# A change to a kernel

A Trainium2 kernel in raw Bass. Each change is traced through the code before it is run; then its result is given, and at the end why.

## The inputs

From the reference program:

~~~python
D_MODEL = 1024
BATCH = 1
SEQ = 256
DEPTH = 2
DEC_BATCH = 1
DEC_SEQ = 2048
PAST_LEN = 128
GRID_W = 64
HEAD_DIM = 64
NORM_EPS = 1e-6
MLSTM_HEADS = 4
MLSTM_W = MLSTM_HEADS * HEAD_DIM
MLSTM_CHUNK = 128
CONV_K = 3
FGATE_BIAS = 3.0
GQA_Q_HEADS = 6
GQA_KV_HEADS = 2
GQA_W = GQA_Q_HEADS * HEAD_DIM
GQA_KV_W = GQA_KV_HEADS * HEAD_DIM
AXIS_DIM = HEAD_DIM // 2
ROPE_THETA = 10000.0
Q_BLOCK = 128
DIL_PATTERNS = ((128, 1), (512, 4), (2048, 16))
DIL_HEADS_PER_GROUP = 2
DIL_HEADS = DIL_HEADS_PER_GROUP * len(DIL_PATTERNS)
DIL_W = DIL_HEADS * HEAD_DIM
MIX_W = MLSTM_W + GQA_W + DIL_W
IN_SPLITS = (MLSTM_W, MLSTM_W, MLSTM_W, MLSTM_W, 4 * MLSTM_HEADS, MLSTM_W,
             GQA_W, GQA_KV_W, GQA_KV_W, GQA_W,
             DIL_W, DIL_W, DIL_W, DIL_W)
IN_COLS = sum(IN_SPLITS)
kernel_name = 'hybrid_mlstm_gqa_dilated_encoder'
F32 = jnp.float32
_drawn_inputs = setup_inputs
def setup_inputs(seed: int = 0) -> dict:
    key = jax.random.key(seed)
    ks = jax.random.split(key, 12)
    nrm = lambda k, s: jax.random.normal(k, s, dtype=F32)
    gate_mask = jnp.asarray(np.repeat(np.array([0.0, 1.0, 0.0, 1.0], np.float32), MLSTM_HEADS))
    return {
        'x_prompt': nrm(ks[0], (BATCH, SEQ, D_MODEL)),
        'x_sample': nrm(ks[1], (DEC_BATCH, DEC_SEQ, D_MODEL)),
        'norm_pre': 1.0 + 0.02 * nrm(ks[2], (DEPTH, D_MODEL)),
        'w_in': nrm(ks[3], (DEPTH, D_MODEL, IN_COLS)) * D_MODEL ** -0.5,
        'mlstm_gate_bias': FGATE_BIAS * gate_mask + 0.1 * nrm(ks[4], (DEPTH, 4 * MLSTM_HEADS)),
        'mlstm_conv_w': nrm(ks[5], (DEPTH, CONV_K, 2 * MLSTM_W)) * CONV_K ** -0.5,
        'mlstm_conv_b': 0.02 * nrm(ks[6], (DEPTH, 2 * MLSTM_W)),
        'mlstm_out_gain': 1.0 + 0.02 * nrm(ks[7], (DEPTH, MLSTM_W)),
        'gqa_q_norm': 1.0 + 0.02 * nrm(ks[8], (DEPTH, HEAD_DIM)),
        'gqa_k_norm': 1.0 + 0.02 * nrm(ks[9], (DEPTH, HEAD_DIM)),
        'w_out': nrm(ks[10], (DEPTH, MIX_W, D_MODEL)) * MIX_W ** -0.5,
        'norm_post': 1.0 + 0.02 * nrm(ks[11], (DEPTH, D_MODEL)),
    }
def setup_inputs(seed=0):
    import zlib
    import numpy as np
    out = dict(_drawn_inputs(seed))
    spreads = {}
    factors = {'gqa_q_norm': 8.0, 'gqa_k_norm': 8.0}
    for name, (base, spread) in spreads.items():
        noise = np.random.default_rng([zlib.crc32(name.encode()), seed]).standard_normal(out[name].shape)
        drawn = base * np.exp(spread * noise) if base else spread * noise
        out[name] = jnp.asarray(drawn.astype(out[name].dtype))
    for name, factor in factors.items():
        out[name] = (out[name] * factor).astype(out[name].dtype)
    return out
~~~

## The kernel

This version passes the check below. Parts that the changes do not touch are left out, as marked.

~~~python
from contextlib import ExitStack
import numpy as np
import concourse.bass as bass
from concourse import mybir
F32 = mybir.dt.float32
F32R = mybir.dt.float32r
ALU = mybir.AluOpType
ACT = mybir.ActivationFunctionType
AX = mybir.AxisListType
P = 128
D_MODEL = 1024
KT = D_MODEL // P
# ... lines 13 to 17 left out
HD = 64
EPS = 1e-6
DMA = 16
CT_MQ, CT_MK, CT_MV = 0, 2, 4
CT_Z, CT_MO = 6, 14
CT_GQ, CT_GK, CT_GV = 16, 19, 20
CT_GATES = 21
CT_DILATED = 22
NCT = 31
CHUNK = 384
NCH = TOK // CHUNK
GQ_HEADS, KV_HEADS = 6, 2
GQ_PER_KV = GQ_HEADS // KV_HEADS
QC = 512
NQC = DEC_SEQ // QC
DIL = ((128, 1), (512, 4), (2048, 16))
NG = len(DIL)
SIDE = 64
PADTOK = SIDE + TOK + SIDE
MH = 4
GR = MH * NT
# ... lines 39 to 41 left out
        self.engine, self.sem, self.base, self.n = engine, sem, base, 0
# ... lines 43 to 52 left out
    before = sum(STORES[s][u] for s in steps[:steps.index(step)])
# ... lines 54 to 75 left out
def at(i, n=1):
    return bass.ds(i, n)
def bc_free(ap, n):
    return ap.unsqueeze(2).to_broadcast([*ap.shape, n])
def rows_of(dram, row0, nrows, col0, ncols):
    return dram[at(row0, nrows), at(col0, ncols)]
KW = P + 2 * SIDE
# ... lines 83 to 88 left out
def zeroed_at(i):
    return NPRE + 2 + i // NZERO * 18 + i % NZERO if i < NG * NZERO else NPRE + 72 + i % NZERO
def zero_regions(k, zeros):
    def halves(planes):
        for e in range(2):
            rows = slice((1 - e) * HD, (2 - e) * HD)
            yield (planes[e, rows, :].rearrange("d (n t) -> d n t", t=SIDE),
                   zeros[rows, :].unsqueeze(1).to_broadcast([HD, TOK // SIDE, SIDE]))
# ... lines 97 to 103 stand in the diff
ORDER = ([CT_DILATED + NG * kind + g for g in range(NG) for kind in range(3)] + list(range(CT_Z, CT_Z + 5))
         + ROTATED + [CT_GATES] + SMOOTHED + [CT_MV, CT_MV + 1, CT_GV] + list(range(CT_Z + 5, CT_Z + 10)))
NDIL = 3 * NG
DL_FIRST = 26
GATES_AT = ORDER.index(CT_GATES) * NCH + NCH + 3
ML_AT = 158
LEAD_AT = ML_AT + NT + 1
MAX_AT = LEAD_AT + 4
# ... lines 112 to 123 left out
def is_stored(s):
    return s >= NDIL * NCH and ORDER[s // NCH] not in ROTATED + SMOOTHED + TURNED
# ... lines 126 to 133 left out
def turned_raw(s):
    n = chunk_of(TURNED, s)
    return n if n is not None and ORDER[s // NCH] not in SMOOTHED else None
def turned_late(s):
    n = chunk_of(TURNED, s)
    return n if n is not None and ORDER[s // NCH] in SMOOTHED else None
def project(k, L, gate_cols, decay, zeros, ident, cols):
    nc = k.nc
    NBLK = NG * NT
    NL, NX, NTR, NML = 3, 4, 3, 3
    W = HD + 1
    NSTEP = 2 * NT
    PER = NT // NCH
    NSLOT = NCT * NCH
    NROT, NSM, NTURN = len(ROTATED) * NCH, len(SMOOTHED) * NCH, TM * NCH
    with ExitStack() as ctx:
        h_lo = sbuf(k, ctx, "h_lo", [P, KT, TOK], F32R)
        with ExitStack() as room:
            qk, mb = ([sbuf(k, room, f"ml_{x}{u}", z) for u in range(NML)] for x, z in (("qk", [P, 6, P]), ("mb", [P, MH, P])))
            kw, causal = (sbuf(k, room, "ml_" + x, z) for x, z in (("kw", [P, MH, HD]), ("causal", [P, 2, P])))
            ml_kv = [sbuf(k, room, f"ml_kv{u}", [P, 2 * MH, W]) for u in range(NML)]
            state, nd, ml_den = (pair(k, room, "ml_" + x, z) for x, z in (
                ("state", [P, 2, 2 * W]), ("nd", [P, MH, W]), ("den", [P, MH])))
# ... lines 157 to 176 left out
        with ExitStack() as rows_room:
            rows = [sbuf(k, rows_room, f"pn_x{u}", [P, D_MODEL]) for u in range(NX)]
# ... lines 179 to 200 left out
        ps_s = [psum(k, ctx, f"dl_ps_s{u}", [P, 2, KW]) for u in range(2)]
# ... lines 202 to 204 left out
        ps_i, ps_n, ps_c = [ps_o, ps_t[0][:].rearrange("p i c -> p (i c)")], ps_v[:].rearrange("p i c -> p (i c)"), ps_t[1][:].rearrange("p i c -> p (i c)")
# ... lines 206 to 221 left out
        loaded = [k.sem(f"dl_loaded{i}") for i in range(NL)]
# ... lines 223 to 233 left out
        y_stored = [k.sem(f"sm_stored{i}") for i in range(4)]
# ... lines 235 to 238 left out
        NA, NV = 14, 32
# ... lines 240 to 247 left out
        def blocks(s):
            j = s - DL_FIRST
            return [i if 0 <= i < NBLK else None for i in (j + 2, j + 1, j)]
# ... lines 251 to 254 left out
        def dilation(pos):
            ct = ORDER[pos] - CT_DILATED
            return divmod(ct, NG) if ct >= 0 else None
# ... lines 258 to 270 left out
        def raw(s):
            return ring[:, tokens(s)]
        def tokens(s):
            return slice(s % NCH * CHUNK, (s % NCH + 1) * CHUNK)
        def row_tokens(t):
            return slice(t * P, (t + 1) * P)
        def of_two(total, u):
            return len(range(u, total, 2))
        def past_transfers(engine, sems, total, each, n):
            if n > 0:
# ... lines 281 to 287 stand in the diff
        def past_first_room(engine):
            engine.wait_ge(stored[0], stored_before(NDIL + 1))
            past(engine, out_ok, NBLK, NBLK)
            for u in range(2):
                engine.wait_ge(dl_stored[u], (L + 1) * (NBLK // 2) * DMA)
        def past_second_room(engine):
            past(engine, lo_ok, NROT, NROT)
            for u in range(2):
                past_transfers(engine, rot_stored, NROT, 1, NROT - u)
        def past_third_room(engine):
            past(engine, tt_turned, NTURN, 2 * NCH)
            for i in range(4):
                engine.wait_ge(y_stored[i], y_stored_value(NSM - 4 + i))
# ... lines 301 to 306 left out
        def past_mlstm(engine):
            past(engine, mm_ok, NSTEP, NSTEP)
# ... lines 309 to 312 left out
        def past_ml_loaded(engine, m):
            past(engine, ml_loaded[m % NML], NSTEP // NML * 3 * DMA, (m // NML + 1) * 3 * DMA)
        def ml_beside(s):
            n = s - ML_AT
            return [m for m in (2 * n, 2 * n + 1) if -2 <= m < NSTEP]
        def gate(which, d, c):
            t = gate_cols[:, d * 4 + which, :].rearrange("p (h c) -> p h c", c=NT)
            return t[:, :, at(c)].rearrange("p h x -> p (h x)")
        def heads(ps):
            return ps[:, 0:MH * W].rearrange("p (h e) -> p h e", e=W)
# ... lines 323 to 327 left out
        def _(sp):
# ... lines 329 to 331 left out
            def load_rows(t):
                past(sp, h_turned, NT, t - NX + 1)
                sp.dma_start(rows[t % NX][:], k.a["y" if L else "x_all"][row_tokens(t), :]).then_inc(x_in[t % NX], DMA)
# ... lines 335 to 341 left out
            def store_columns(pos):
# ... lines 343 to 351 left out
                else:
                    for h in range(2):
                        rows = slice(h * HD, (h + 1) * HD)
                        sp.dma_start(k.a["dil_q"][g, h, rows], stage[u][rows, :]).then_inc(stored[u], DMA)
            def store_chunk(s):
# ... lines 357 to 361 left out
                sp.dma_start(k.a["proj"][ORDER[s // NCH]][:, tokens(s)], raw(s)).then_inc(stored[s % 2], DMA)
            def load_block(j):
# ... lines 364 to 373 left out
                sp.dma_start(q[i][:], k.a["dil_q"][g][:, :, n * P:(n + 1) * P].rearrange("h p t -> p h t")).then_inc(loaded[i], DMA)
                sp.dma_start(kv[i][:], k.a["dil_kv"][g][:, :, n * P:n * P + KW].rearrange("c p t -> p c t")).then_inc(loaded[i], DMA)
                sp.dma_start(dist[i][:], k.a["dil_dist"][g, n]).then_inc(loaded[i], DMA)
            def store_block(j):
                past(sp, out_ok, NBLK, j + 1)
                sp.dma_start(k.a["dil_out"][j // NT, (j % NT) * P:(j % NT + 1) * P, :],
                             out[j % 2][:].rearrange("p h e -> p (h e)")).then_inc(dl_stored[j % 2], DMA)
            def load_gates():
# ... lines 382 to 387 left out
                for d in range(2):
                    for t, r in ((gi, 0), (gf, MH)):
                        rows = k.a["proj"][CT_GATES, d * 2 * MH + r:d * 2 * MH + r + MH, :]
                        sp.dma_start(t[d][:], rows.rearrange("h (c l) -> (h c) l", l=P)).then_inc(g_in, DMA)
# ... lines 392 to 395 left out
            def load_ends():
                sp.wait_ge(hop, (L * 8 + 2) * DMA)
                for d in range(2):
                    sp.dma_start(m_in[d][:], k.a["gate_ends"][d].rearrange("(h c) x -> h c x", h=MH)).then_inc(hop, DMA)
            def store_stabilisers():
                sp.wait_ge(sv, L * NV + NV2)
                for d in range(2):
                    sp.dma_start(k.a["gate_m"][d].rearrange("(h c) -> h c", h=MH), m_out[d][:]).then_inc(hop, DMA)
# ... lines 404 to 412 left out
            def load_decays():
                sp.wait_ge(g_out, (L * 8 + 4) * DMA)
                for d in range(2):
                    for half in range(2):
                        dec_e = k.a["gate_dec"][d].rearrange("(r e c) -> e r c", e=2, c=NT)[half]
                        sp.dma_start(decay[half * HD:(half + 1) * HD, d], dec_e.partition_broadcast(HD)).then_inc(g_out, DMA)
            def load_trig(r, s):
# ... lines 420 to 423 left out
                sp.dma_start(trig[r % 2][:], k.a["trig"][:, :, tokens(s)].rearrange("x p t -> p x t")).then_inc(trig_in[r % 2], DMA)
            def swap_halves(r, s):
                past_evicted(sp, s)
                past(sp, add_ok, NROT, r - 1)
                for i in range(2):
                    sp.dma_start(swapped[r % 2][i:P:2, :], ring[1 - i:P:2, tokens(s)]).then_inc(sw_in[r % 2], DMA)
            def store_rotated(r, s):
                j = ORDER[s // NCH] - CT_GQ
                past(sp, lo_ok, NROT, r + 1)
                sp.dma_start(k.a["gqk"][:, j][:, :, tokens(s)].rearrange("x p t -> p x t"), parts[r % 2][:].bitcast(F32)
                             ).then_inc(rot_stored[r % 2], DMA)
# ... lines 435 to 446 stand in the diff
                past(sp, tt_ok, NTURN, n + 1)
                sp.dma_start(k.a["tokmaj"][tokens(s), col * P:(col + 1) * P].rearrange("(n p) c -> p n c", p=P),
                             t_out[n % 2][:]).then_inc(t_stored[n % 2], DMA)
            def load_step(m):
                (d, c), u = step(m), m % NML
                if m == 0:
                    past_fourth_room(sp)
# ... lines 454 to 456 left out
                past(sp, mm_ok, NSTEP, m - NML + 1)
                sp.dma_start(qk[u][:], k.a["mqk"][:, :, row_tokens(c)].rearrange("c p t -> p c t")).then_inc(ml_loaded[u], DMA)
                sp.dma_start(ml_kv[u][:, :, 0:HD],
                             k.a["tokmaj"][row_tokens(c), 0:2 * MH * HD].rearrange("t (h e) -> t h e", e=HD)).then_inc(ml_loaded[u], DMA)
                M_rows = k.a["gate_M"][d].rearrange("(h c) l -> c h l", c=NT)[at(c)].rearrange("c h l -> (c h) l")
                sp.dma_start(mb[u][:], M_rows.partition_broadcast(P)).then_inc(ml_loaded[u], DMA)
            def store_step(m):
                d, c = step(m)
                past(sp, h_out_ok, NSTEP, m + 1)
# ... lines 466 to 497 left out
            for s in range(NPRE, NSLOT + 1):
# ... lines 499 to 518 left out
                for m in ml_beside(s):
                    if 0 <= m - 1:
                        store_step(m - 1)
                    if 0 <= m < NSTEP - NML:
                        load_step(m + NML)
                if s == ML_AT + NT:
                    store_step(NSTEP - 1)
# ... lines 526 to 529 left out
                if chunk_of(ROTATED, s - 2) is not None:
                    load_trig(chunk_of(ROTATED, s - 2), s - 2)
                    swap_halves(chunk_of(ROTATED, s - 2), s - 2)
                if chunk_of(ROTATED, s - 6) is not None:
                    store_rotated(chunk_of(ROTATED, s - 6), s - 6)
                if chunk_of(SMOOTHED, s - 5) is not None:
                    store_smooth(chunk_of(SMOOTHED, s - 5), s - 5)
                late = turned_late(s - 6) if chunk_of(SMOOTHED, s - 6) is not None else None
                if late is not None:
                    store_turned(late, s - 6)
                if turned_raw(s - 3) is not None:
                    store_turned(turned_raw(s - 3), s - 3)
            for u in range(2):
                sp.wait_ge(stored[u], stored_value(L, "project", u, STORES["project"][u]))
                sp.wait_ge(dl_stored[u], (L + 1) * (NBLK // 2) * DMA)
                past_transfers(sp, rot_stored, NROT, 1, NROT - u)
                past_transfers(sp, t_stored, NTURN, 1, NTURN - u)
            for u in range(4):
                sp.wait_ge(y_stored[u], y_stored_value(NSM - 4 + u))
# ... lines 549 to 557 left out
        def _(pe):
            def chunk(s, rows_=range(KT)):
                pos, c = place(s)
                u, tok = pos % 2, slice(c * CHUNK, (c + 1) * CHUNK)
# ... lines 562 to 567 left out
                for t in rows_:
                    for i, (wt, ht) in enumerate(((w_hi, h_hi), (w_hi, h_lo), (w_lo, h_hi))):
                        mm = pe.matmul(acc[s % 2][:, 0:CHUNK], wt[u][:, t, :], ht[:, t, tok],
                                       start=(t == 0 and i == 0), stop=(t == KT - 1 and i == 2))
                if KT - 1 in rows_:
                    mm.then_inc(done, 1)
            def turn_rows(t):
                past(pe, h_ok, NT, t + 1)
                past(pe, hlo_ok, NT, t - NTR + 1)
                for j in range(KT):
                    mm = pe.transpose(tr[t % NTR][:, j, :], rows[t % NX][:, j * P:(j + 1) * P], ident)
                mm.then_inc(h_turned, 1)
            def score(j):
                u, i = j % 2, j % NL
                pe.wait_ge(loaded[i], (L * (NBLK // NL) + j // NL + 1) * 3 * DMA)
                past(pe, bias_ok, NBLK, j - 1)
                for h in range(2):
                    mm = pe.matmul(ps_s[u][:, h, :], q[i][:, h, :], kv[i][:, 0, :], start=True, stop=True)
                mm.then_inc(s_ok, 1)
            def turn_values(j):
                past(pe, vc_ok, NBLK, j)
                for t in new_values(j):
                    mm = pe.transpose(ps_v[:, t, :], kv[j % NL][:, 1, t * P:(t + 1) * P], ident)
                mm.then_inc(vt_ok, 1)
            def turn(j):
                u = j % 2
                past(pe, p_ok, NBLK, j + 1)
                past(pe, pt_ok, NBLK, j - 1)
                for h in range(2):
                    for t in range(2):
                        mm = pe.transpose(ps_t[u][:, h * 2 + t, :], sb_[u][:, h, t * P:(t + 1) * P], ident)
                mm.then_inc(turned, 1)
            def weigh(j):
                u = j % 2
                past(pe, pt_ok, NBLK, j + 1)
                past(pe, vc_ok, NBLK, j + 1)
                past(pe, out_ok, NBLK, j)
                for h in range(2):
                    for t in range(2):
                        mm = pe.matmul(ps_o[:, h * HD:(h + 1) * HD], pt[:, h * 2 + t, :],
                                       v_t[:, place_of_values(j, t), h * HD:(h + 1) * HD], start=(t == 0), stop=(t == 1))
                mm.then_inc(pv_ok, 1)
            def turn_gates():
                past(pe, sv, NV, NV)
                for d in range(2):
                    for i, t in enumerate((a_, wi, em, kws)):
                        mm = pe.transpose(ps_g[d][:, i, 0:GR], t[d][:], ident[0:GR, 0:GR])
                    mm.then_inc(g_turned, 1)
            def sum_squares(r):
                if r == 0:
                    past(pe, fill_ok, NFILL, NFILL)
                    past(pe, bias_ok, NBLK, NBLK)
                past(pe, sq_ok, NROT, r + 1)
                past(pe, lnss_ok, NROT, r - 1)
                bank = ps_s[r % 2][:].rearrange("p h t -> p (h t)")[:, 0:CHUNK]
                pe.matmul(bank, blk[:], sq[r % 2][:], start=True, stop=True).then_inc(ss_ok, 1)
            def turn_chunk(n, source):
                if n == 0:
                    past(pe, pt_ok, NBLK, NBLK)
                past(pe, tt_ok, NTURN, n - 1)
                for i in range(CHUNK // P):
                    mm = pe.transpose(ps_t[n % 2][:, i, :], source[:, i * P:(i + 1) * P], ident)
                mm.then_inc(tt_turned, 1)
            def ml_scores(m):
                u = m % NML
                if m == 0:
# ... lines 634 to 642 stand in the diff
                if m == 0:
# ... lines 644 to 651 stand in the diff
                for pr in range(2):
                    both_ = slice(pr * 2, pr * 2 + 2)
                    mm = pe.matmul(ps_c[:, pr * 2 * W:(pr + 1) * 2 * W], kw[:, both_, :].rearrange("p e f -> p (e f)"),
                                   ml_kv[u][:, MH + pr * 2:MH + pr * 2 + 2, :].rearrange("p e f -> p (e f)"),
                                   start=True, stop=True)
                mm.then_inc(inc_ok, 1)
                past(pe, at_ok, NSTEP, m + 1)
                past(pe, nd_ok, NSTEP, m)
                for h in range(MH):
                    mm = pe.matmul(ps_n[:, h * W:(h + 1) * W], mb[u][:, h, :], ml_kv[u][:, MH + h, :], start=True, stop=True)
                mm.then_inc(mm_ok, 1)
            def max_product(m):
                if m == 0:
                    pe.wait_ge(kv_in, (L + 1) * 2 * DMA)
                    pe.wait_ge(q_in, (L * GQ_HEADS + 1) * 3 * DMA)
                    past(pe, at_ok, NSTEP, NSTEP)
                past(pe, max_read, NMAX, m - 1)
                pe.matmul(ps_s[m % 2][:].rearrange("p h t -> p (h t)"), q_hi2[:, m // 4 * P:(m // 4 + 1) * P],
                          k_both[:, SEQ + m % 4 * QC:SEQ + (m % 4 + 1) * QC], start=True, stop=True).then_inc(max_done, 1)
            def max_rows():
                past(pe, nmax_ga, NITEM, 1)
                for q_ in range(4):
                    mm = pe.matmul(ps_s[0][:].rearrange("p h t -> p (h t)")[0:2, q_ * P:(q_ + 1) * P], k_nmax[0][:, q_, :],
                                   ident_r[:], start=True, stop=True)
                mm.then_inc(row_done, 1)
# ... lines 677 to 679 left out
                more = list(range(PER * c + PER, min(PER * c + 2 * PER, NT)))
                for t in more[:1]:
                    turn_rows(t)
                chunk(2 * c)
                for t in more[1:]:
                    turn_rows(t)
                chunk(2 * c + 1)
            for s in range(NPRE, NSLOT):
# ... lines 688 to 705 stand in the diff
                    max_product(m)
                if s == MAX_AT + NMAX0 // MAXES:
                    max_rows()
                if chunk_of(ROTATED, s - 3) is not None:
                    sum_squares(chunk_of(ROTATED, s - 3))
                if turned_raw(s - 2) is not None:
                    past_evicted(pe, s - 2)
                    turn_chunk(turned_raw(s - 2), raw(s - 2))
                if turned_late(s - 5) is not None:
                    v = chunk_of(SMOOTHED, s - 5)
                    past(pe, smooth_ok, NSM, v + 1)
                    turn_chunk(turned_late(s - 5), y[v % 4])
        def past_chunk(engine, s):
            if is_stored(s):
                past_stored(engine, s)
            r, v, n = chunk_of(ROTATED, s), chunk_of(SMOOTHED, s), turned_raw(s)
            if r is not None:
# ... lines 723 to 725 left out
            if v is not None:
                past(engine, conv_ok, NSM, v + (2 if s % NCH + 1 < NCH else 1))
            if n is not None:
# ... lines 729 to 752 left out
        def _(act):
# ... lines 754 to 760 left out
            def root_mean_square(t):
                u, st = t % NX, Steps(act, stats, (L * NT + t) * 2)
                act.wait_ge(x_in[u], (L * len(range(u, NT, NX)) + t // NX + 1) * DMA)
                st.mark(nc.scalar.activation(h_lo[:, :, row_tokens(t)], rows[u][:].rearrange("p (j c) -> p j c", c=P), ACT.Square,
# ... lines 765 to 780 left out
            def copy_values(j):
                past(act, vt_ok, NBLK, j + 1)
                past(act, pv_ok, NBLK, j - 1)
# ... lines 784 to 786 left out
            def copy_turned(j):
                u = j % 2
                past(act, p_ok, NBLK, j + 1)
                past(act, lse_ok, NBLK, j - 1)
                nc.scalar.activation(lnd[u][:], den[u][:, 0:2], ACT.Ln).then_inc(ln_ok, 1)
                past(act, turned, NBLK, j + 1)
                past(act, pv_ok, NBLK, j)
# ... lines 794 to 827 left out
            def root(r):
                past(act, ss_ok, NROT, r + 1)
                past(act, lo_ok, NROT, r - 1)
                bank = ps_s[r % 2][:].rearrange("p h t -> p (h t)")[:, 0:CHUNK]
# ... lines 832 to 835 left out
                past(act, sum_ok, NROT, r + 1)
                past_transfers(act, rot_stored, NROT, 1, r - 1)
                nc.scalar.copy(parts[r % 2][:, 0, :], rs[r % 2][:]).then_inc(hi_ok, 1)
            def middle_tap(v, s):
                ct = ORDER[s // NCH]
                if v == 0:
                    act.wait_ge(const_in, consts_value(L, "project"))
                    past_second_room(act)
# ... lines 844 to 850 stand in the diff
                t = e[v % 2]
                past(act, conv_ok, NSM, v + 1)
                past(act, smooth_ok, NSM, v - 1)
                nc.scalar.activation(t[:], y[v % 4][:], ACT.Abs).then_inc(log_ok, 1)
                past(act, log_ok, NSM * 3, v * 3 + 1)
                nc.scalar.activation(t[:], t[:], ACT.Exp, scale=-1.0).then_inc(log_ok, 1)
                past(act, log_ok, NSM * 3, v * 3 + 2)
                nc.scalar.activation(t[:], t[:], ACT.Ln, bias=cols["one"]).then_inc(log_ok, 1)
# ... lines 859 to 861 left out
            def ml_weights(m):
                (d, c), u = step(m), m % NML
                past(act, arg_ok, NSTEP, m + 1)
                for h in range(MH):
                    ins = nc.scalar.activation(mb[u][:, h, :], mb[u][:, h, :], ACT.Exp, bias=gate_cols[:, d * 4, at(c + h * NT)])
# ... lines 867 to 873 left out
            def row():
                past(act, row_done, NITEM, 1)
                past(act, ga_fill_v, NFILLV_GA, 4)
                nc.scalar.copy(q_lom[HD:HD + 1, :], ps_s[0][:].rearrange("p h t -> p (h t)")[0:1, :]).then_inc(row_ok, 1)
# ... lines 878 to 882 left out
            act.dma_start(pre_gain[:], k.a["gain_pre"][at(L), :].partition_broadcast(P)).then_inc(gain_in, DMA)
# ... lines 884 to 903 left out
            for s in range(NPRE, NSLOT):
# ... lines 905 to 909 left out
                scored, turning, _ = blocks(s)
                if turning is not None:
# ... lines 912 to 943 left out
        def _(dve):
# ... lines 945 to 951 left out
            def scale_rows(t):
                u = t % NX
                past(dve, rstd_ok, NT, t + 1)
                nc.vector.scalar_tensor_tensor(out=rows[u][:], in0=rows[u][:], scalar=stat[u][:, 2:3], in1=pre_gain[:],
                                               op0=ALU.mult, op1=ALU.mult).then_inc(h_ok, 1)
# ... lines 957 to 972 left out
            def denominators(j):
                u = j % 2
                past(dve, ln_ok, NBLK, j + 1)
                past(dve, out_ok, NBLK, j - 1)
                nc.vector.reciprocal(den[u][:, 2:4], den[u][:, 0:2]).then_inc(chain, 1)
                past(dve, dl_stored[u], NBLK // 2 * DMA, j // 2 * DMA)
                lse = out[u][:, :, HD:HD + 1].rearrange("p h x -> p (h x)")
                nc.vector.tensor_tensor(lse, lnd[u][:], nmax[u][:], ALU.subtract).then_inc(lse_ok, 1)
            def output(j):
                u = j % 2
                past(dve, pv_ok, NBLK, j + 1)
                past(dve, lse_ok, NBLK, j + 1)
                past(dve, chain, NBLK, j + 1)
                nc.vector.tensor_tensor(out[u][:, :, 0:HD], ps_o[:, 0:2 * HD].rearrange("p (h e) -> p h e", e=HD),
                                        bc_free(den[u][:, 2:4], HD), ALU.mult).then_inc(out_ok, 1)
            def gate_sums():
# ... lines 989 to 1001 left out
                for d in range(2):
                    st.mark(nc.vector.tensor_tensor_scan(flow(b, d), flow(mn, d), zero[:], 0.0, ALU.add, ALU.add))
                st.join()
                for d in range(2):
                    st.mark(nc.vector.scalar_tensor_tensor(out=a_[d][:], in0=gi[d][:], scalar=bias[:, 2 * d:2 * d + 1],
                                                           in1=b[d][:], op0=ALU.add, op1=ALU.subtract))
# ... lines 1008 to 1014 left out
            def gate_stabilisers():
                st = gates
                dve.wait_ge(hop, (L * 8 + 4) * DMA)
                def run(d, out_, in_):
                    st.mark(nc.vector.tensor_tensor_scan(m_out[d][:, out_], m_in[d][:, in_, 0], m_in[d][:, in_, 1], 0.0,
                                                         ALU.max, ALU.add))
                run(0, slice(1, NTP), slice(0, NTP - 1))
                run(0, slice(NTP + 1, NT), slice(NTP, NT - 1))
                run(1, slice(0, NTP - 1), slice(1, NTP))
                run(1, slice(NT - 2, NTP - 1, -1), slice(NT - 1, NTP, -1))
# ... lines 1025 to 1027 left out
            def gate_maxima():
                st = gates
                dve.wait_ge(hop, (L + 1) * 8 * DMA)
                for d in range(2):
                    st.mark(nc.vector.tensor_tensor_scan(flow(M, d), flow(a_, d), zero[:], m_col[d][:, 0:1], ALU.max, ALU.add))
                st.join()
                for d in range(2):
                    st.mark(nc.vector.tensor_tensor(bm[d][:], b[d][:], M[d][:], ALU.add))
                    st.mark(nc.vector.tensor_scalar(n_end[d][:, 0:1], ends_of(M, d), -1.0, None, ALU.mult))
                for d in range(2):
                    st.mark(nc.vector.tensor_scalar(n_end[d][:, 1:2], ends_of(M, d), -1.0, None, ALU.mult))
            def gate_carries():
                st = gates
                dve.wait_ge(sa, L * NA + NA)
                for d in range(2):
                    st.mark(nc.vector.tensor_scalar(wi[d][:], wi[d][:], carries[:, d:d + 1], None, ALU.mult))
                    st.mark(nc.vector.tensor_scalar(dec[d][:], dec[d][:], carries[:, d:d + 1], None, ALU.mult))
                assert st.n == NV3, st.n
            def ml_start():
                past_fourth_room(dve)
                for d in range(2):
                    nc.vector.memset(state[d][:], 0.0).then_inc(ml_fill, 1)
                for u in range(NML):
                    nc.vector.memset(ml_kv[u][:, MH:, HD:W], 1.0).then_inc(ml_fill, 1)
                past(dve, ml_fill, 2 + NML, 2 + NML)
            def weigh_scores(m):
                u = m % NML
                past(dve, ml_w_ok, NSTEP, m + 1)
                past(dve, ml_s_ok, NSTEP, m + 1)
                nc.vector.tensor_tensor(mb[u][:], mb[u][:], ps_s[m % 2][:].rearrange("p h (x t) -> p (h x) t", t=P),
                                        ALU.mult).then_inc(at_ok, 1)
            def ml_outputs(m):
                d, c = step(m)
                st = Steps(dve, ml_chain, (L * NSTEP + m) * 4)
# ... lines 1062 to 1072 stand in the diff
                past(dve, nd_ok, NSTEP, m + 1)
                dcol = nd[d][:, :, HD:W].rearrange("p h x -> p (h x)")
                st.mark(nc.vector.scalar_tensor_tensor(out=ml_den[d][:], in0=dcol, scalar=-1.0, in1=dcol,
                                                       op0=ALU.mult, op1=ALU.max))
                st.join()
                st.mark(nc.vector.tensor_tensor(ml_den[d][:], ml_den[d][:], gate(2, d, c), ALU.max))
                st.join()
                st.mark(nc.vector.reciprocal(ml_den[d][:], ml_den[d][:]))
                st.join()
                nc.vector.tensor_tensor(nd[d][:, :, 0:HD], nd[d][:, :, 0:HD], bc_free(ml_den[d][:], HD), ALU.mult).then_inc(h_out_ok, 1)
# ... lines 1083 to 1089 left out
            def maximum(m):
                past(dve, max_done, NMAX, m + 1)
                nc.vector.tensor_reduce(mx[0][:, m // 4, m % 4:m % 4 + 1], ps_s[m % 2][:].rearrange("p h t -> p (h t)"), AX.X,
# ... lines 1093 to 1096 left out
            def scale_gains():
                dve.wait_ge(const_in, consts_value(L, "project"))
                for t in (gain, gain_sw):
                    nc.vector.tensor_tensor(t[:], t[:], scale[:], ALU.mult).then_inc(fill_ok, 1)
                past(dve, fill_ok, NFILL, NFILL)
            def rotate(r, s):
# ... lines 1103 to 1108 left out
                nc.vector.scalar_tensor_tensor(out=t1[u][:], in0=raw(s), scalar=gain[:, j:j + 1], in1=trig[u][:, 0, :],
                                               op0=ALU.mult, op1=ALU.mult).then_inc(t1_ok, 1)
                past(dve, t1_ok, NROT, r + 1)
                past(dve, x_ok, NROT, r + 1)
                nc.vector.scalar_tensor_tensor(out=t1[u][:], in0=swapped[u][:], scalar=gain_sw[:, j:j + 1], in1=t1[u][:],
                                               op0=ALU.mult, op1=ALU.add).then_inc(add_ok, 1)
            def normalise(r):
# ... lines 1116 to 1118 left out
                nc.vector.tensor_tensor(rs[u][:], t1[u][:], rs[u][:], ALU.mult).then_inc(sum_ok, 1)
# ... lines 1120 to 1123 left out
            def outer_taps(v, s):
                ct, t = ORDER[s // NCH], y[v % 4]
# ... lines 1126 to 1133 left out
                for i, (f, g, s0, s1) in enumerate(spans):
                    f = max(f, s0 + 1)
                    ins = nc.vector.scalar_tensor_tensor(out=t[:, f - a:g - a], in0=x[:, f - 1:g - 1], scalar=par[:, ct, 0:1],
                                                         in1=t[:, f - a:g - a], op0=ALU.mult, op1=ALU.add)
                st.mark(ins)
                st.join()
                for i, (f, g, s0, s1) in enumerate(spans):
                    g = min(g, s1 - 1)
                    ins = nc.vector.scalar_tensor_tensor(out=t[:, f - a:g - a], in0=x[:, f + 1:g + 1], scalar=par[:, ct, 2:3],
                                                         in1=t[:, f - a:g - a], op0=ALU.mult, op1=ALU.add)
# ... lines 1144 to 1148 left out
            def gated(v, s):
                ct = ORDER[s // NCH]
                past(dve, sig_ok, NSM, v + 1)
                nc.vector.scalar_tensor_tensor(out=y[v % 4][:], in0=y[v % 4][:], scalar=sm_scale[:, ct:ct + 1], in1=e[v % 2][:],
                                               op0=ALU.mult, op1=ALU.mult).then_inc(smooth_ok, 1)
# ... lines 1154 to 1172 left out
            evict(dve, copy, NPRE - 1, ev_dve)
            for s in range(NPRE, NSLOT):
                for new in range(3, NCT):
                    if s == split_slot(new):
                        split(new)
                if s == NPRE + 1:
                    scale_gains()
                for half in range(2):
# ... lines 1181 to 1197 stand in the diff
                    ml_start()
                if s == LEAD_AT:
                    fill_queries()
                for m in maxes_beside(s):
                    maximum(m)
                if chunk_of(ROTATED, s - 5) is not None:
                    low_part(chunk_of(ROTATED, s - 5))
                if chunk_of(ROTATED, s - 4) is not None:
                    normalise(chunk_of(ROTATED, s - 4))
                if chunk_of(ROTATED, s - 3) is not None:
                    rotate(chunk_of(ROTATED, s - 3), s - 3)
                if chunk_of(SMOOTHED, s - 4) is not None:
                    gated(chunk_of(SMOOTHED, s - 4), s - 4)
                if chunk_of(SMOOTHED, s - 2) is not None:
                    outer_taps(chunk_of(SMOOTHED, s - 2), s - 2)
                if chunk_of(SMOOTHED, s - 3) is not None:
                    log_sigmoid(chunk_of(SMOOTHED, s - 3))
        @block.gpsimd
        def _(pool):
            def sine_part(r):
# ... lines 1218 to 1220 left out
                nc.gpsimd.tensor_tensor(swapped[u][:], swapped[u][:], trig[u][:, 1, :], ALU.mult).then_inc(x_ok, 1)
            def mask(m):
                d, u = m % 2, m % NML
                past_ml_loaded(pool, m)
                nc.gpsimd.tensor_tensor(mb[u][:], causal[:, d, :].unsqueeze(1).to_broadcast([P, MH, P]), mb[u][:],
                                        ALU.subtract).then_inc(arg_ok, 1)
            def weigh_keys(m):
                (d, c), u = step(m), m % NML
                past_ml_loaded(pool, m)
                past(pool, inc_ok, NSTEP, m)
                nc.gpsimd.tensor_tensor(kw[:], ml_kv[u][:, 0:MH, 0:HD], bc_free(gate(3, d, c), HD), ALU.mult).then_inc(kw_ok, 1)
# ... lines 1232 to 1236 left out
            for m in range(1, NSTEP + 1):
                if m < NSTEP:
# ... lines 1239 to 1242 left out
NZ = 8
def finish_buffers(k, ctx):
    b = {}
    b["z"] = [sbuf(k, ctx, f"fi_z{v}", [P, NZ + 2, P]) for v in range(3)]
    b["hm"] = [sbuf(k, ctx, "fi_hm0", [P, 2, MH, HD])]
    b["eo"] = sbuf(k, ctx, "fi_eo", [P, MH, HD])
# ... lines 1249 to 1252 left out
    b["hm"] += [sbuf(k, ctx, f"fi_hm{v}", [P, 2, MH, HD]) for v in (1, 2)]
    b["dl"] = [sbuf(k, ctx, f"fi_dl{v}", [P, NG, 2, HD + 1]) for v in range(3)]
    b["gq"] = [sbuf(k, ctx, "fi_gq0", [P, 3, P])]
    b["hsq"] = sbuf(k, ctx, "fi_hsq", [P, MH, HD])
    b["hst"] = sbuf(k, ctx, "fi_hst", [P, 3, MH])
# ... lines 1258 to 1275 left out
def finish(k, L, ident, cols, w_hi, w_lo, buffers, banks, past_gqo):
    nc = k.nc
    NV = 4
# ... lines 1279 to 1283 left out
    loaded = [k.sem(f"fi_loaded{v}") for v in range(NV)]
# ... lines 1285 to 1308 left out
    def sync(sp):
        def loads(c):
# ... lines 1311 to 1315 left out
            for g, (_, dil) in enumerate(DIL):
                seq = k.a["dil_out"][g][s0:s1, :].rearrange("(r j) e -> j r e", r=dil)
                sp.dma_start(dl[v][:, g].rearrange("p h e -> p (h e)"), seq[at((c * P - s0) // dil, P // dil)]).then_inc(s, DMA)
# ... lines 1319 to 1323 left out
        def load_gains(part):
            if part == 0:
                sp.dma_start(mgain[:], k.a["gain_mlstm"][at(L)].rearrange("a p c -> p (a c)")).then_inc(const_in, DMA)
            else:
                sp.dma_start(gpost[:], k.a["gain_post"][at(L), :].partition_broadcast(P)).then_inc(const_in, DMA)
# ... lines 1329 to 1340 left out
    def gpsimd(pool):
        def add_directions(c):
            v = c % NV
            pool.wait_ge(loaded[v], loaded_value(c))
            nc.gpsimd.tensor_tensor(hm[v][:, 0], hm[v][:, 0], hm[v][:, 1], ALU.add).then_inc(hs_ok, 1)
# ... lines 1346 to 1351 left out
        def mix_gq(c):
# ... lines 1353 to 1356 left out
            nc.gpsimd.tensor_tensor(mix[:, 2:5, :], gq[v][:], z[v][:, 2:5, :], ALU.mult).then_inc(gqz_ok, 1)
        def residual(c):
# ... lines 1359 to 1362 left out
            nc.gpsimd.tensor_tensor(xo[u][:], x[u][:], y[:], ALU.add).then_inc(x_ok, 1)
# ... lines 1364 to 1372 left out
    def scalar(act):
        def log_part(c, steps=(0, 1, 2)):
            t, v = e[c % 2], c % NV
            st = Steps(act, sig_chain, number(c) * 2 + steps[0])
            if 0 in steps:
                act.wait_ge(loaded[v], loaded_value(c))
# ... lines 1379 to 1422 left out
    def vector(dve):
        def squares(c):
# ... lines 1425 to 1436 left out
            nc.vector.tensor_reduce(hst[:, 0, :], hsq[:], AX.X, ALU.add).then_inc(hss_ok, 1)
            return st
        def normalise(c, st):
# ... lines 1440 to 1451 left out
            nc.vector.tensor_tensor(hm[v][:, 0], eo[:], bc_free(hst[:, 2, :], HD), ALU.mult).then_inc(hn_ok, 1)
        def gate_mixed(c, st):
# ... lines 1454 to 1462 left out
            nc.vector.tensor_tensor(mix[:, 5:8, :], ps_d[:, 0:3, :], z[v][:, 5:8, :], ALU.mult).then_inc(mix_ok, 1)
# ... lines 1464 to 1467 left out
        def scale_rows(c):
# ... lines 1469 to 1471 left out
            nc.vector.scalar_tensor_tensor(out=y[:], in0=ps_y[c % 2][:], scalar=yst[:, 2:3], in1=gpost[:],
                                           op0=ALU.mult, op1=ALU.mult).then_inc(yn_ok, 1)
# ... lines 1474 to 1491 left out
    def tensor(pe):
        def turn_o(c):
            past(pe, sig_ok, c + 1)
            for j in range(2):
                mm = pe.transpose(ps_o[:, j * P:(j + 1) * P], e[c % 2][:, NZ + j, :], ident)
            mm.then_inc(o_ok, 1)
        def turn_heads(c):
# ... lines 1499 to 1502 left out
            for g in range(NG):
                mm = pe.transpose(ps_d[:, g, :], od[:, g].rearrange("p h e -> p (h e)"), ident)
            mm.then_inc(turned, 1)
        def multiply(c, half):
# ... lines 1507 to 1512 left out
            for t in range(KT):
                mm = pe.matmul(ps_y[u][:, cols_], m_lo[u][:, t, :], w_hi[:, t, cols_], start=False, stop=(t == KT - 1))
# ... lines 1515 to 1526 left out
def attend_gqa(k, L, lead, ident, cols, zeros, w_hi, w_lo):
# ... lines 1528 to 1530 left out
    with ExitStack() as ctx:
# ... lines 1532 to 1556 left out
        ps_s = [psum(k, ctx, f"ga_ps_s{r}", [P, QC]) for r in range(2)]
# ... lines 1558 to 1565 left out
        (scored, phi_ok, exped, plo_pool, plo_dve, pv_done, max_done, max_read, nmax_ok, row_done, row_ok, rden_ok, o_ok) = (
            k.sem("ga_" + s) for s in ("scored", "phi_ok", "exped", "plo_pool", "plo_dve", "pv_done", "max_done",
# ... lines 1568 to 1624 left out
        def _(sp):
# ... lines 1626 to 1633 left out
            def load_w(i):
                t, half = w_half(i)
                past(sp, wlo_ok, WEIGHTS, NCT + i - 1)
                sp.dma_start(w_raw[(NCT + i) % 2][:], k.a["w_out"][L, t][:, half]).then_inc(w_in[(NCT + i) % 2], DMA)
# ... lines 1638 to 1685 left out
        def _(pe):
# ... lines 1687 to 1697 left out
            def max_rows(o):
                past(pe, nmax_ok, NI, o + 1)
                for q in range(width(o) // P):
                    mm = pe.matmul(ps_m[0:2, q * P:(q + 1) * P], nmax[o % 2][:, q, :], ident_r[:], start=True, stop=True)
                mm.then_inc(row_done, 1)
            def scores(f):
# ... lines 1704 to 1710 left out
                pe.matmul(ps_s[f % 2][:, 0:w], k_one[g][:, tile], q_lom[c][:, 0:w], start=False, stop=True).then_inc(scored, 1)
            def weigh(f):
                o, kt = TILES[f]
                g, u, w, r = ITEMS[o][0] // GQ_PER_KV, bank(o), width(o), f % 4
                first, last = f == FIRST[o], f + 1 == FIRST[o + 1]
                if first:
                    past(pe, o_ok, NI, before_in_bank(o))
                past(pe, phi_ok, NTILE, f + 1)
                pe.matmul(ps_o[u][:, 0:w], v_hi[g][:, key_tile(f), :], p_hi[r][:, 0:w], start=first, stop=False)
                pe.matmul(ps_o[u][:, 0:w], v_lo[g][:, key_tile(f), :], p_hi[r][:, 0:w], start=False, stop=False)
                low_ready(pe, f)
                pe.matmul(ps_o[u][:, 0:w], v_hi[g][:, key_tile(f), :], p_lo[r][:, 0:w], start=False, stop=last).then_inc(pv_done, 1)
# ... lines 1723 to 1755 left out
        def _(act):
            def exp_tile(f):
# ... lines 1758 to 1760 left out
                nc.scalar.activation(p_hi[r][:, 0:w], ps_s[f % 2][:, 0:w], ACT.Exp).then_inc(phi_ok, 1)
                low_ready(act, f - 2)
                nc.scalar.activation(prob[f % 2][:, 0:w], ps_s[f % 2][:, 0:w], ACT.Exp).then_inc(exped, 1)
# ... lines 1764 to 1785 left out
            for f in range(NTILE):
# ... lines 1787 to 1803 left out
                if f in SPLIT_AT:
                    i = SPLIT_AT.index(f)
                    t, half = w_half(i)
                    act.wait_ge(w_in[(NCT + i) % 2], weights_value(L, NCT + i))
                    nc.scalar.copy(w_hi[:, t, half], w_raw[(NCT + i) % 2][:]).then_inc(whi_ok, 1)
# ... lines 1809 to 1828 left out
        def _(pool):
            add_directions, gate, mix_gq, slot = gpsimd(pool)
            for f in range(NTILE):
                if not by_dve(f):
                    low_half(pool, nc.gpsimd, f, plo_pool)
                elif f - 4 in SPLIT_AT:
                    i = SPLIT_AT.index(f - 4)
                    t, half = w_half(i)
# ... lines 1837 to 1850 left out
        def _(dve):
# ... lines 1852 to 1871 left out
            def output(o):
                u, w = bank(o), width(o)
                divided.join()
                before = len([j for j in range(o) if bank(j) == u])
                if before:
                    dve.wait_ge(stored[u], stored_from(u, before))
                nc.vector.tensor_tensor(o_t[u][:, 0:w], ps_o[u][0:HD, 0:w], rden[u][:, 0:w], ALU.mult).then_inc(o_ok, 1)
# ... lines 1879 to 1916 left out
def constants():
    c = {"ident": np.eye(P, dtype=np.float32)}
    half = HD // 2
# ... lines 1920 to 1950 left out
def encoder(nc, arrays):
    with ExitStack() as ctx:
# ... lines 1953 to 1970 left out
        decay = sbuf(k, ctx, "decay", [P, 2, 2, NT])
# ... lines 1972 to 1992 left out
        for L in range(DEPTH):
# ... lines 1994 to 1999 left out
def laid_out(inputs):
# ... lines 2001 to 2007 left out
    halves = np.arange(HD).reshape(2, HD // 2).T.reshape(-1)
# ... lines 2009 to 2014 left out
    qk = np.stack([np.tile(f["gqa_q_norm"][:, halves], (1, 2))] * 3 + [np.tile(f["gqa_k_norm"][:, halves], (1, 2))], axis=-1)
# ... lines 2016 to 2036 left out
~~~

## The check

Each version is built for the chip and then run in the instruction-level simulator with its race detector on. The run must end, and the outputs must be finite and agree with the reference within bounds. A version can fail by a data race, a semaphore race, a deadlock, NaN or inf, wrong values, a read of memory that it has not written, or a refusal by the build. The simulator fills memory that was never written with NaN and refuses most reads of bytes that still belong to an earlier tile.

## Change 1, to the kernel above

~~~diff
--- before.py
+++ after.py
@@ -97,7 +97,7 @@
     groups = [[(k.a["dil_kv"][g, c, :, a:a + SIDE], zeros[:]) for a in (0, SIDE + TOK) for c in range(2)]
               + list(halves(k.a["dil_q"][g])) for g in range(NG)]
     return [region for group in groups for region in group] + [
-        region for r in range(2) for region in halves(k.a["mqk"][2 + 2 * r:4 + 2 * r])]
+        region for r in range(2) for region in halves(k.a["mqk"][2 * r:2 * r + 2])]
 ROTATED = [CT_GK, CT_GQ, CT_GQ + 1, CT_GQ + 2]
 SMOOTHED = [CT_MK, CT_MK + 1, CT_MQ, CT_MQ + 1]
 TURNED = [CT_MK, CT_MK + 1, CT_MV, CT_MV + 1, CT_GV]
@@ -281,7 +281,7 @@
                 u = (n - 1) % len(sems)
                 engine.wait_ge(sems[u], (L * len(range(u, total, len(sems))) + (n - 1) // len(sems) + 1) * each * DMA)
         def y_transfers(v):
-            return 2 if SMOOTHED[v // NCH] in TURNED else 1
+            return 1 if SMOOTHED[v // NCH] in TURNED else 2
         def y_stored_value(v):
             u = v % 4
             return (L * sum(y_transfers(i) for i in range(u, NSM, 4)) + sum(y_transfers(i) for i in range(u, v + 1, 4))) * DMA
@@ -435,12 +435,12 @@
             def store_smooth(v, s):
                 ct = ORDER[s // NCH]
                 past(sp, smooth_ok, NSM, v + 1)
-                if ct < CT_MK:
-                    sp.dma_start(k.a["mqk"][ct - CT_MQ][:, tokens(s)], y[v % 4][:]).then_inc(y_stored[v % 4], DMA)
+                if ct >= CT_MK:
+                    sp.dma_start(k.a["mqk"][4 + ct - CT_MK][:, tokens(s)], y[v % 4][:]).then_inc(y_stored[v % 4], DMA)
                 else:
                     for half in range(2):
                         rows = slice(half * HD, (half + 1) * HD)
-                        sp.dma_start(k.a["mqk"][2 + (ct - CT_MK) * 2 + half, rows, tokens(s)], y[v % 4][rows, :]
+                        sp.dma_start(k.a["mqk"][(ct - CT_MQ) * 2 + half, rows, tokens(s)], y[v % 4][rows, :]
                                      ).then_inc(y_stored[v % 4], DMA)
             def store_turned(n, s):
                 col = {CT_MK: 0, CT_MK + 1: 1, CT_MV: 2, CT_MV + 1: 3, CT_GV: 4}[ORDER[s // NCH]]
@@ -634,9 +634,9 @@
                     past(pe, lnss_ok, NROT, NROT)
                 past_ml_loaded(pe, m)
                 past(pe, at_ok, NSTEP, m - 1)
-                for h in range(MH):
-                    mm = pe.matmul(ps_s[m % 2][:].rearrange("p h t -> p (h t)")[:, h * P:(h + 1) * P], qk[u][:, 2 + h, :],
-                                   qk[u][:, h // 2, :], start=True, stop=True)
+                for pr in range(2):
+                    mm = pe.matmul(ps_s[m % 2][:].rearrange("p h t -> p (h t)")[:, pr * KW:(pr + 1) * KW], qk[u][:, 4 + pr, :],
+                                   qk[u][:, pr * 2:pr * 2 + 2, :], start=True, stop=True)
                 mm.then_inc(ml_s_ok, 1)
             def ml_products(m):
                 (d, c), u = step(m), m % NML
@@ -644,8 +644,8 @@
                     past(pe, ml_fill, 2 + NML, 2 + NML)
                     past(pe, tt_ok, NTURN, NTURN)
                 past(pe, state_ok, NSTEP, m - 1)
-                for pr in range(2):
-                    pe.matmul(ps_i[m % 2][:, pr * 2 * W:(pr + 1) * 2 * W], qk[u][:, pr, :], state[d][:, pr, :],
+                for h in range(MH):
+                    pe.matmul(ps_i[m % 2][:, h * W:(h + 1) * W], qk[u][:, h, :], state[d][:, h // 2, h % 2 * W:(h % 2 + 1) * W],
                               start=True, stop=True)
                 past(pe, kw_ok, NSTEP, m + 1)
                 past(pe, state_ok, NSTEP, m)
@@ -688,18 +688,18 @@
                 for half in range(2):
                     chunk(s, range(half * KT // 2, (half + 1) * KT // 2))
                     for m in ml_beside(s)[half:half + 1]:
+                        if 0 <= m + 1 < NSTEP:
+                            ml_scores(m + 1)
                         if m >= 0:
                             ml_products(m)
-                        if 0 <= m + 1 < NSTEP:
-                            ml_scores(m + 1)
                 scored, turning, weighed = blocks(s)
-                if scored is not None:
-                    score(scored)
-                    turn_values(scored)
+                if weighed is not None:
+                    weigh(weighed)
                 if turning is not None:
                     turn(turning)
-                if weighed is not None:
-                    weigh(weighed)
+                if scored is not None:
+                    turn_values(scored)
+                    score(scored)
                 if s == GATES_AT + 14:
                     turn_gates()
                 for m in maxes_beside(s):
@@ -844,7 +844,7 @@
                 past_evicted(act, s)
                 if v >= 4:
                     act.wait_ge(y_stored[v % 4], y_stored_value(v - 4))
-                    if SMOOTHED[(v - 4) // NCH] in TURNED:
+                    if y_transfers(v - 4) == 1:
                         past(act, tt_turned, NTURN, v - 4 + 1)
                 nc.scalar.activation(y[v % 4][:], raw(s), ACT.Identity, scale=par[:, ct, 1:2], bias=par[:, ct, 3:4]).then_inc(mid_ok, 1)
             def log_part(v):
@@ -1062,11 +1062,10 @@
                 past(dve, mm_ok, NSTEP, m + 1)
                 past(dve, mh_stored[d], NT * DMA, m // 2 * DMA)
                 st.mark(nc.vector.tensor_tensor(nd[d][:], heads(ps_i[m % 2]), bc_free(gate(1, d, c), W), ALU.mult))
-                for h in range(MH):
-                    pr, rows, own = h // 2, slice(h % 2 * HD, (h % 2 + 1) * HD), slice(h % 2 * W, (h % 2 + 1) * W)
+                for pr in range(2):
                     ins = nc.vector.scalar_tensor_tensor(
-                        out=state[d][rows, pr, own], in0=state[d][rows, pr, own], scalar=decay[rows, d, pr, at(c)],
-                        in1=ps_c[rows, h * W:(h + 1) * W], op0=ALU.mult, op1=ALU.add)
+                        out=state[d][:, pr, :], in0=state[d][:, pr, :], scalar=decay[:, d, pr, at(c)],
+                        in1=ps_c[:, pr * 2 * W:(pr + 1) * 2 * W], op0=ALU.mult, op1=ALU.add)
                 ins.then_inc(state_ok, 1)
                 st.join()
                 nc.vector.tensor_tensor(nd[d][:], nd[d][:], heads(ps_n), ALU.add).then_inc(nd_ok, 1)
@@ -1181,17 +1180,17 @@
                     if half and s % 2 == 1:
                         evict(dve, copy, s, ev_dve)
                     for m in ml_beside(s)[half:half + 1]:
+                        if 0 <= m + 1 < NSTEP:
+                            weigh_scores(m + 1)
                         if m >= 0:
                             ml_outputs(m)
-                        if 0 <= m + 1 < NSTEP:
-                            weigh_scores(m + 1)
                 scored, turning, weighed = blocks(s)
+                if weighed is not None:
+                    output(weighed)
+                if turning is not None:
+                    denominators(turning)
                 if scored is not None:
                     bias_scores(scored)
-                if turning is not None:
-                    denominators(turning)
-                if weighed is not None:
-                    output(weighed)
                 if s - GATES_AT in GATE_STEPS:
                     GATE_STEPS[s - GATES_AT]()
                 if s == ML_AT - 3:
~~~

### Trace

1. Hunks in order.
   - `zero_regions`: the zeroed `mqk` planes become 0 to 3 instead of 2 to 5.
   - `y_transfers`: 1 for the key tiles, 2 for the query tiles.
   - `store_smooth`: whole key tiles go to planes 4 and 5, split query halves to planes 0 to 3.
   - `ml_scores`: two matmuls of 256 columns into `ps_s[m % 2]`.
   - `ml_products`: four matmuls of 65 columns into `ps_i[m % 2]`.
   - PE loop: `ml_scores(m + 1)` before `ml_products(m)`; the dilated work becomes `weigh`, `turn`, `turn_values`, `score`.
   - `middle_tap`: the test becomes `y_transfers(v - 4) == 1`.
   - `ml_outputs`: two full-height state updates replace four quarter updates.
   - DVE loop: `weigh_scores(m + 1)` first; then `output`, `denominators`, `bias_scores`.

2. Do the zeros and stores cover all six planes? `halves` zeroes rows 64..127 of plane e=0 and rows 0..63 of plane e=1, for pairs (0,1) and (2,3). Query tile ct=0 stores half 0 to plane 0 rows 0..63 and half 1 to plane 1 rows 64..127; ct=1 fills planes 2 and 3. Keys ct=2,3 go to `4 + ct - CT_MK` = 4 and 5. Each byte is written once and the region count stays at four, so the layout is complete.

3. Do the `y_stored` counts agree? TOK = 2304, so NCH = 6 and NSM = 24. v = 0..11 are keys, one DMA each; v = 12..23 are queries, two each. For u=0 in layer 0: v=0,4,8 give 16, 32, 48; v=12 gives 80; v=20 gives 144. `y_stored_value` sums the same function. In `middle_tap`, `y_transfers(v - 4) == 1` is true exactly for tiles in TURNED, the same condition as before. The counts match.

4. Are the scores the same? `qk[u][:, 4 + pr, :]` is stationary [128,128], and the moving operand `qk[u][:, pr*2:pr*2+2, :]` gives 256 columns. For head 2pr+i the query plane is zero in the other head's rows, so the contraction leaves that head's 64 dimensions. Columns 0..255 and 256..511 fill one 2 KiB bank, all with `start=True` and with no accumulation to lose. The head order matches `(h x)` in `weigh_scores`.

5. Does the inter-chunk product tolerate a full state? The update now writes off-diagonal blocks with other-head products. These start from `memset(state[d][:], 0.0)` and stay finite; `qk[u][:, h, :]` multiplies the foreign rows by zero. The slice `h % 2 * W` picks the own block. `decay[:, d, pr, at(c)]` is [P,1] with each half's rows carrying its own head's value. `ps_c` columns pr*130..pr*130+129 are wholly written by the unchanged `kw` matmul. The DVE instruction has one PSUM tensor input and one SBUF tensor input, all starting at partition 0. It is legal, and the values hold.

6. Can the mLSTM reorder deadlock? On PE, `ml_scores(m+1)` waits `at_ok` to m, which is `weigh_scores(m-1)` from an earlier trip; that also frees `ps_s[(m+1) % 2]`. For m=0 it waits on nothing from `at_ok`; for m=5 it needs `weigh_scores(4)`; for m = NSTEP-1 the guard skips it. On DVE, `weigh_scores(m+1)` now precedes `ml_outputs(m)` and waits `ml_s_ok` m+2, which PE gives before `ml_products(m)`. `ml_products(m)` waits `at_ok` m+1 and `state_ok` m, that is `ml_outputs(m-1)`, earlier on DVE. `load_step(m+1)` waits `mm_ok` m-1. No printed cycle appears; the ACT and GpSimd loop bodies are partly left out.

7. The dilated reorder, `weigh` first. With j = s - 26, `weigh(j)` waits `pt_ok` j+1, `vc_ok` j+1 and `out_ok` j. These cover `pt`, `v_t` and `ps_o` by itself, without the earlier `turn` or `score` calls. `turn(j+1)` waits `p_ok` j+2 and `pt_ok` j, covering `sb_` and `ps_t`. Both are self-contained.

8. DVE order: `output(j)` waits `pv_ok`, `lse_ok` and `chain`, the last two met by `denominators(j)` in the slot before. `denominators(j+1)` waits `ln_ok` j+2 from ACT, `out_ok` j and the earlier store. `bias_scores(j+2)` comes later than before, and nothing earlier in the slot waits on it. The ACT slot body is left out, so its order cannot be checked fully.

9. Now `turn_values` before `score`. What orders the `kv` load before the transposes? `load_block` issues `sp.dma_start(kv[i][:], ...).then_inc(loaded[i], DMA)`. The wait is in `score`: `pe.wait_ge(loaded[i], (L * (NBLK // NL) + j // NL + 1) * 3 * DMA)`. `turn_values` has only `past(pe, vc_ok, NBLK, j)` and then reads `kv[j % NL][:, 1, ...]`. Previously the PE queue met the `loaded` wait in `score(j)` first, so `turn_values(j)` inherited it. Now it runs ahead of that wait.

10. First trip: s = 24, j = -2, so `weighed` and `turning` are None and `scored` = 0. PE runs `turn_values(0)`: the `vc_ok` threshold asks for no block of this layer, and `kv[0]` is read. Only afterwards does `score(0)` wait `loaded[0]` >= 48. Middle trip, j=3: `turn_values(3)` waits `vc_ok` for blocks 0..2 and reads `kv[0]`, which `load_block(3)` refills; the wait for 96 follows in `score(3)`. In the last block too the wait on `loaded` follows in `score`.

11. Does another wait imply the load? `vc_ok` j proves `copy_values(j-1)`, hence `turn_values(j-1)`. For the first blocks, `weigh(j-2)` and `turn(j-1)` before it prove earlier blocks only: `p_ok` for j-1 goes back to `score(j-1)` and the load of j-1, in another slot of `loaded`. The projection chunk waits concern weights and accumulators. The Trainium skill's DMA page states that one queue's DMAs are not ordered in completion and that only the full completion increment shows that data has landed. So issuing the load early closes nothing.

12. Weighing: the layout, counts and mLSTM arithmetic close. `turn_values(j)` reads `kv[j % NL]` with no wait that orders the DMA write before it, on the first blocks, block 0 among them. A detector that follows semaphore order should report this even when the DMA happens to finish in time. The unordered access exists on every schedule. Forecast: a data race between the `kv` load and the PE transposes.

Verdict before the run: it fails with a data race (chance of passing: 4 in 100).

### Result

The version failed with a data race.

~~~text
RaceCondition: Single-core race (core 0)
READ(dl_kv00) without proper synchronization with prior op WRITE(dl_kv00) that updates dl_loaded0 to 32, but this READ only waited on dl_loaded0 >= 0. The prior op is SDMA packets on HWDGE queue of SP (qSPDynamicHW) engines 0,1,2,3,4,5,6,7,8,9,10,11,12,13,14,15 (#43 on engine 0).
Prior Instruction I-153 :  SP DMACopy out=[dt.float32@dl_kv00_set:[[512, 128], [256, 2], [1, 256]]] in=[dt.float32@dil_kv_set:[[2432, 128], [311296, 2], [1, 256]]] queue=qSPDynamicHW mode=Copy oob_is_err=True cce_op=AluOpType.bypass single_packet=False ant_dge_precooked=True  update:S[dl_loaded0]+=16
Current Instruction I-2272 :  PE Matmult out=[dt.float32@dl_ps_v0_set:[[512, 128], [1, 128]]] in=[dt.float32@ident_set:[[128, 128], [1, 128]], dt.float32@dl_kv00_set+256:[[512, 128], [1, 128]]] start_tensor_calc=True stop_tensor_calc=True is_transpose=True tile_size=(128, 128) tile_position=(0, 0) 
~~~

## Trying a fix

Steps 9 and 10 found it: I-2272, the transpose in `turn_values(0)`, reads `dl_kv00` after waiting `dl_loaded0` >= 0, while I-153, block 0's second load, raises it to 32. `turn_values` needs its own full-count wait; this keeps `turn_values` before `score`.

~~~diff
--- before.py
+++ after.py
@@ -586,4 +586,5 @@
                 mm.then_inc(s_ok, 1)
             def turn_values(j):
+                pe.wait_ge(loaded[j % NL], (L * (NBLK // NL) + j // NL + 1) * 3 * DMA)
                 past(pe, vc_ok, NBLK, j)
                 for t in new_values(j):
~~~

The wait asks for all three loads of block j, 48 for block 0, before any transpose reads `kv`, and `score(j)` inherits it. No increment changes. The main risk is in the left-out waits of `load_block`: if they rely on `vt_ok` to cover the score as well, a refill could now race with it. A left-out ACT order could also deadlock. The printed `bias_ok` and `turning` structure make both unlikely. Chance of passing: 82 in 100.

The patched version passed the check.

The run confirms that the wait at the head of `turn_values` removes the race, and that neither doubt of the forecast, over the left-out `load_block` and ACT lines, came true in the simulator; the patched version was not run on a chip. The patch cures the fault and gives up no part of the reorder. The equal wait kept in `score` is now always met when reached. No other printed place needs the mend.

## Why change 1 failed

The rule comes from the Trainium skill's page on DMA: only the full completion increment shows that a DMA's data has landed, so a read of that data must be ordered after its landing, here by a wait for the full count of `loaded[i]`, its own or one that it inherits. Before the change `score(scored)` ran just before `turn_values(scored)` on PE, and its wait on `loaded[i]` covered both.

A chip would be exposed too: a late load lets the transposes take unlanded values, or those of the block that held the slot before, into `ps_v`. Whether timing would expose it there was not run.

The trace in hindsight. The forecast was right. Step 9 decided it by finding the load wait in `score` behind the moved `turn_values`, step 10 gave the first case, block 0, and step 11 excluded an implied wait for the first blocks; these three hold. Steps 6 and 8 rested partly on left-out loop bodies and said so. The patched version differs from the failing one only by one added wait, so the doubts over the `mqk` layout, the `y_stored` counts, the full-height state update and the mLSTM and DVE orders are settled for the simulator as one whole; no hunk was tested alone.

To carry over. When two calls on one engine swap places, check whether the earlier one carried a wait, for a DMA's completion or for another engine, that the later one relied on.
